# A change to a kernel

A Trainium2 kernel in raw Bass. Each change is traced through the code before it is run; then its result is given, and at the end why.

## The inputs

From the reference program:

~~~python
D_MODEL = 1024
BATCH = 1
SEQ = 256
DEPTH = 1
RET_HEADS = 4
RET_QK_DIM = 128
RET_V_DIM = 256
RET_CHUNK = 128
RET_QK_W = RET_HEADS * RET_QK_DIM
RET_V_W = RET_HEADS * RET_V_DIM
NA_HEADS = 8
NA_HEAD_DIM = 64
NA_W = NA_HEADS * NA_HEAD_DIM
GRID_W = 64
NA_WIN_ROWS = 8
NA_WIN_COLS = 16
NA_Q_BLOCK_COLS = 16
NA_K_BLOCK_COLS = 32
NA_REL_ROWS = 2 * NA_WIN_ROWS - 1
NA_REL_COLS = 2 * NA_WIN_COLS - 1
D_FF = 2816
RMS_EPS = 1e-6
ROPE_BASE = 10000.0
NEG_INF = -1e30
MIX_SPLITS = (RET_QK_W, RET_QK_W, RET_V_W, RET_V_W, NA_W, NA_W, NA_W, D_MODEL, D_MODEL)
MIX_IN_W = sum(MIX_SPLITS)
DEPTH_2 = 2
N_MIXERS = 2
N_MOBA_LAYERS = (DEPTH_2 + 1) // 2
N_DIFF_LAYERS = DEPTH_2 // 2
MOBA_HEAD_DIM = 64
MOBA_HEADS = D_MODEL // MOBA_HEAD_DIM
MOBA_BLOCK = 256
MOBA_TOPK = 3
MOBA_Q_CHUNK = 16
DIFF_HEAD_DIM = 64
DIFF_HEADS = D_MODEL // (2 * DIFF_HEAD_DIM)
DIFF_Q_BLOCK = 128
D_FF_2 = 4 * D_MODEL
ROPE_THETA = 500000.0
MOBA_ROT = MOBA_HEAD_DIM // 4
LN_EPS = 1e-5
def setup_inputs(seed=0):
    out = dict(first_inputs(seed))
    for name, value in second_inputs(seed + 1).items():
        if name != "x":
            out[name + "_2"] = value
    return out
def setup_inputs(seed=0):
    import zlib
    import numpy as np
    out = dict(_drawn_inputs(seed))
    spreads = {}
    factors = {'na_rel_bias': 8.0,
     'ffn2_post_norm': 3.357,
     'diff_lam_q1_2': 5.783,
     'diff_lam_k1_2': 4.168,
     'diff_lam_k2_2': 3.695,
     'diff_subln_g_2': 8.0}
    for name, (base, spread) in spreads.items():
        noise = np.random.default_rng([zlib.crc32(name.encode()), seed]).standard_normal(out[name].shape)
        drawn = base * np.exp(spread * noise) if base else spread * noise
        out[name] = __import__('jax').numpy.asarray(drawn.astype(out[name].dtype))
    for name, factor in factors.items():
        out[name] = (out[name] * factor).astype(out[name].dtype)
    return out
~~~

## The kernel

This version passes the check below. Parts that the changes do not touch are left out, as marked.

~~~python
from contextlib import ExitStack
import math
import numpy as np
import concourse.bass as bass
from concourse import mybir
ALU = mybir.AluOpType
ACT = mybir.ActivationFunctionType
AX = mybir.AxisListType
F32 = mybir.dt.float32
F32R = mybir.dt.float32r
U32 = mybir.dt.uint32
I32 = mybir.dt.int32
P = 128
SEQ = 256
NT = SEQ // P
D = 1024
KD = D // P
BANK = 512
D_FF = 2816
FF_B = 256
N_FF = D_FF // FF_B
D_MLP = 4096
MLP_B = 512
N_MLP = D_MLP // MLP_B
# ... lines 25 to 27 left out
UNIT = 2048
# ... lines 29 to 32 left out
NA_H, NA_D = 8, 64
# ... lines 34 to 38 left out
HD = 64
# ... lines 40 to 47 left out
N_MIX = len(MIX_BLOCKS)
QKV_BLOCKS = [("q", 0), ("k", 0), ("v", 0), ("q", 1), ("k", 1), ("v", 1)]
# ... lines 50 to 53 left out
U_MOBA = U_FFN2 + 3 * N_FF
U_MLP1 = U_MOBA + 2 * len(QKV_BLOCKS) + 4
U_DIFF = U_MLP1 + 4 * N_MLP
U_MLP2 = U_DIFF + 2 * len(QKV_BLOCKS) + 4
# ... lines 58 to 62 left out
PB_MIX, PB_MOBA = 0, N_MIX
PB_DIFF = N_MIX + len(QKV_BLOCKS)
S_FFN1, S_MIX, S_FFN2, S_MOBA, S_MLP1, S_DIFF, S_MLP2 = range(7)
LAST_UNIT = {S_FFN1: U_MIX - 1, S_MIX: U_FFN2 - 1, S_FFN2: U_MOBA - 1, S_MOBA: U_MLP1 - 1, S_MLP1: U_DIFF - 1,
             S_DIFF: U_MLP2 - 1, S_MLP2: N_UNITS - 1}
CH_NA, CH_RET, CH_MERGED, CH_MOBA_O, CH_DIFF_O = 0, 4, 12, 20, 28
RMS_STAGES, LN_STAGES = (S_FFN1, S_MIX, S_FFN2), (S_MOBA, S_MLP1, S_DIFF)
BY_UNIT = (S_MIX, S_MOBA, S_DIFF)
LATE = (S_MLP1, S_MLP2)
ROOTED = (S_MOBA, S_MLP1, S_DIFF, S_MLP2)
PARTS_BEFORE = {S_FFN1: 0, S_MIX: 3, S_FFN2: 5, S_MOBA: 8, S_MLP1: 10, S_DIFF: 13, S_MLP2: 15}
OUT_BANK = {S_FFN1: 0, S_MIX: 4, S_FFN2: 0, S_MOBA: 4, S_MLP1: 0, S_DIFF: 4, S_MLP2: 0}
# ... lines 75 to 86 left out
def by_pairs(b, t, h):
    return h == 0 and (1 <= b and t == 0 or b == S_DIFF)
def pair_no(b, t):
    return b + (b > S_DIFF) + t
# ... lines 91 to 117 left out
        self.sem, self.n = sem, 0
# ... lines 119 to 123 left out
def two_blocks_kernel(nc, d, out):
    with ExitStack() as ctx:
        def sb(name, shape, dt=F32):
            return ctx.enter_context(nc.sbuf_tensor(name, shape, dt))
        def sem(name):
            return ctx.enter_context(nc.semaphore(name))
# ... lines 130 to 165 left out
        rstd = sb("rstd", [P, NT])
        sq_x = sb("sq_x", [P, NT])
        rstd_x = sb("rstd_x", [P, NT])
        newton = sb("newton", [P, 4, 4 * NT])
        moments = sb("moments", [P, NT, 2])
        head_sq = sb("head_sq", [P, 4, NT])
        head_rstd = sb("head_rstd", [P, 4 * NT])
        head_eps = sb("head_eps", [P, 4, NT])
        head_root = sb("head_root", [P, 2, 2 * NT])
        shift = sb("shift", [P, NT])
        top = sb("top", [P, 2, 2, NT])
        total = sb("total", [P, 4, 4])
        inv = sb("inv", [P, 4])
# ... lines 179 to 184 stand in the diff
            return ps[:, b * BANK:(b + n) * BANK]
        def part(off, n, t=None):
            v = area[:, off:off + n]
            return v if t is None else v.rearrange("p (t n) -> p t n", t=t)
# ... lines 189 to 201 stand in the diff
        stage = [part(7168, 1024, NT), part(8192, 1024, NT)]
        bias = [part(10240, 512, NT), part(10752, 512, NT)]
        scr = [part(11264 + 512 * i, 512) for i in range(5)]
        ret_probs, decays = scr[0:2], scr[2:4]
        decay_tmp = scr[4]
        na_scores, na_probs, na_probsT = scr[0], scr[1:3], scr[3:5]
        q2T = [part(0, 1024, 4), part(1024, 1024, 4)]
        k2T = [part(2048, 1024, 4), part(3072, 1024, 4)]
        v2 = part(4096, 2048, NT)
        stage2 = [part(6144, 1024, NT), part(7168, 1024, NT)]
        o2 = part(8192, 2048, NT)
        probs = [part(10240, 768), part(11008, 768)]
        moba_probsT = part(11776, 768)
        probs_w, diff_probsT = part(11776, 384), part(12160, 384)
        rope2_t = [part(12544 + 128 * i, 128, NT) for i in range(4)]
        causal = part(13056, 3 * P)
        rot2 = part(13440, 4 * 8 * ROT).rearrange("p (c t n) -> p c t n", c=2, t=NT)
        vec_rows, later_rows, adab_rows = area[0:32, 0:P], area[0:64, 4608:4608 + P], area[0:96, 4608 + P:4608 + 2 * P]
        rel = area[0:REL_USED * NA_H, 11264 - P:11264]
# ... lines 221 to 225 left out
        turned_lo, turned_sum, turned_sq = part(0, 512, 2), part(512, 512, 2), part(1024, 512, 2)
# ... lines 227 to 229 left out
        row_ffn = part(12288, D)
        lam_in, lam_prod = part(4096, 4 * HD, 4), part(4096 + 4 * HD, HD)
        ada_mlp = part(4096, 2 * UNIT)
        squares_of = aux[:, 3584:4096].rearrange("p (t n) -> p t n", t=NT)
        quarter_f32 = [aux[:, 3072:3584], aux[:, 3584:4096]]
        sq_dump = part(0, 4 * BANK, 4)
# ... lines 236 to 242 left out
        sq_done = sem("sq_done")
        shift_done = sem("shift_done")
        x_quarter, z_quarter = sem("x_quarter"), sem("z_quarter")
        xT_done, xT_out, xT_lo_done = sem("xT_done"), sem("xT_out"), sem("xT_lo_done")
        var_done, root_done = sem("var_done"), sem("root_done")
        xT_pair, xT_lo_pair = sem("xT_pair"), sem("xT_lo_pair")
        z_half, xT_half = sem("z_half"), sem("xT_half")
        third_part_taken = sem("third_part_taken")
        xT_hi_pair, xT_hi_done = sem("xT_hi_pair"), sem("xT_hi_done")
        norm_in, norm_root = sem("norm_in"), sem("norm_root")
        chunksT = sem("chunksT")
        ch_act, ch_lo = sem("ch_act"), sem("ch_lo")
        x_new = sem("x_new")
# ... lines 256 to 261 stand in the diff
        vec_step, pool_step = sem("vec_step"), sem("pool_step")
        ld_ident, ld_x = sem("ld_ident"), [[sem(f"ld_x{t}{h}") for h in range(2)] for t in range(NT)]
        table_zero, still_zero = sem("table_zero"), sem("still_zero")
        first_landed, first_hi, first_lo = sem("first_landed"), sem("first_hi"), sem("first_lo")
        first_x, first_x_hi = sem("first_x"), sem("first_x_hi")
        ld_gain = sem("ld_gain")
        ld_vec, ld_vec2, ld_const, ld_row, ld_tab = sem("ld_vec"), sem("ld_vec2"), sem("ld_const"), sem("ld_row"), sem("ld_tab")
        vecT, vec_out, c_done = sem("vecT"), sem("vec_out"), sem("c_done")
        small_exp, small_in = sem("small_exp"), sem("small_in")
        exponent_done, decay_done = sem("exponent_done"), sem("decay_done")
        ret_s, ret_p, ret_y, ret_sq, ret_out = (sem("ret_" + n) for n in ("scores", "probs", "sums", "squares", "out"))
        gate_rg, gated, half_merged, merged = sem("gate_rg"), sem("gated"), sem("half_merged"), sem("merged")
        rel_zero, rel_in, rel_out, bias_in = (sem(n) for n in ("rel_zero", "rel_in", "rel_out", "bias_in"))
# ... lines 275 to 293 left out
        def out_part(s, t, n):
            return bank(OUT_BANK[s] + 2 * t + n)
# ... lines 296 to 302 left out
        def _(sp):
# ... lines 304 to 404 left out
            qkv_out(U_MOBA, d["moba_w_in_2"][0], d["moba_w_out_2"][0])
            mlp(U_MLP1, 0)
            qkv_out(U_DIFF, d["diff_w_in_2"][0], d["diff_w_out_2"][0])
# ... lines 408 to 423 left out
        def _(pe):
# ... lines 425 to 430 left out
            def in_unit(u, lhs, c0, banks, first, last, ch=None, part=False, tiles=range(NT), middle=None):
# ... lines 432 to 434 left out
                for t in tiles:
                    for k in range(4):
# ... lines 437 to 441 left out
                        mm = three(bank(banks[t]), lhs[0][:, c, tile(t)], lhs[1][:, c, tile(t)], rhi[:, k, :],
# ... lines 443 to 445 left out
                    elif part:
                        mm.then_inc(part_done, 1)
            def down_part(u, h, c0, t, n, first, last):
                rhi = hi_w[:, ring_slot(u), :].rearrange("p (k n) -> p k n", k=2)
                rlo = lo_w[:, ring_slot(u), :].rearrange("p (k n) -> p k n", k=2)
                for k in range(2):
                    mm = three(bank(2 * t + n), h[0][:, h[2] + c0 + k, tile(t)], h[1][:, h[2] + c0 + k, tile(t)],
# ... lines 453 to 486 left out
            def x_quarter_T(b, t, h, src):
# ... lines 488 to 491 left out
                else:
                    pe.wait_ge(z_quarter, quarter(b - 1 - S_MOBA, t, h))
# ... lines 494 to 497 left out
            def entry_unit(u, b, t, block, half, between=None):
# ... lines 499 to 505 left out
                for k in range(4):
# ... lines 507 to 510 left out
                    mm = three(bank(4 + 2 * block + t), xT_hi[:, 4 * half + k, tile(t)], xT_lo[:, 4 * half + k, tile(t)],
# ... lines 512 to 514 left out
            def late_T(b, pair):
                if pair == 0:
                    pe.wait_ge(z_half, LATE.index(b) + 1)
                else:
                    pe.wait_ge(z_quarter, quarter(b - 1 - S_MOBA, 0, 0))
# ... lines 520 to 525 left out
            def by_high(u, t, k):
                c, rhi = 4 * u + k, opening_parts(u)[0]
                pe.matmul(bank(4 + t), xT_hi[:, c, tile(t)], rhi[:, k, :], start=c == 0, stop=False)
                pe.matmul(bank(4 + t), xT_lo[:, c, tile(t)], rhi[:, k, :], start=False, stop=False)
            def by_low(u, t, k):
                c, rlo = 4 * u + k, opening_parts(u)[1]
                return pe.matmul(bank(4 + t), xT_hi[:, c, tile(t)], rlo[:, k, :], start=False, stop=c == KD - 1)
# ... lines 533 to 589 left out
            def late_entry(u0, b):
# ... lines 591 to 593 left out
                def x_high(u, block, half, t, ks, parts=(0, 1)):
                    for k in ks:
                        for part in parts:
                            mm = pe.matmul(bank(4 + 2 * block + t), xT_hi[:, 4 * half + k, tile(t)], weights(u)[part][:, k, :],
                                           start=half == 0 and k == 0 and part == 0, stop=False)
                    return mm
                def x_low(u, block, half, t, ks):
                    for k in ks:
                        mm = pe.matmul(bank(4 + 2 * block + t), xT_lo[:, 4 * half + k, tile(t)], weights(u)[0][:, k, :],
# ... lines 603 to 640 left out
            def transposes(src, col0, n, off0):
                for c in range(n):
                    for t in range(NT):
                        off = off0 + c * SEQ + t * P
                        mm = pe.transpose(ps[:, off:off + P], src[:, t, col0 + c * P:col0 + (c + 1) * P], ident[:, :])
                return mm
# ... lines 647 to 659 left out
            def later_vectors_T():
                pe.wait_ge(ld_vec2, VEC_LOADS_2)
                off = 2 * BANK
                pe.transpose(ps[:, off:off + 64], later_rows[0:64, 0:P], ident[0:64, 0:64])
                pe.transpose(ps[:, off + P:off + P + 96], adab_rows[:, :], ident[0:96, 0:96]).then_inc(vecT, 1)
# ... lines 665 to 694 left out
            def mlp(s, u0, b0, t0):
                def up_turned(j):
# ... lines 697 to 704 left out
                    for f in range(2):
                        dst, cols = bank(pair + f), slice(f * P, (f + 1) * P)
# ... lines 707 to 736 left out
            def proj(u0, pb, b, half, tiles=range(NT)):
                if b >= 2 and half == 0 and 0 in tiles:
                    pe.wait_ge(proj_out, pb + b - 1)
# ... lines 740 to 746 left out
            idle_products(3)
            pe.wait_ge(ld_ident, 16)
            x_quarter_T(0, 0, 0, x)
            pe.wait_ge(ld_gain, 16)
            pe.transpose(ps[:, 2 * BANK:2 * BANK + KD], vec_rows[0:KD, :], ident[0:KD, 0:KD]).then_inc(vecT, 1)
            idle_products(3)
            first_unit()
            pe.wait_ge(ld_vec, VEC_LOADS)
            pe.transpose(ps[:, 3 * BANK:3 * BANK + 32], vec_rows[0:32, :], ident[0:32, 0:32]).then_inc(vecT, 1)
            second_unit()
            for t in range(NT):
                entry_unit(U_FFN1 + 2, 0, t, 1, 0)
# ... lines 759 to 776 stand in the diff
                    for m in range(NT):
                        off = (2 + h % 2) * BANK + t * RET_DV
                        mm = pe.matmul(ps[:, off:off + RET_DV],
                                       ret_probs[h % 2][:, m * SEQ + t * P:m * SEQ + (t + 1) * P],
# ... lines 781 to 787 stand in the diff
                for e in range(2):
# ... lines 789 to 795 stand in the diff
                pe.wait_ge(na_shares, h + 1)
                pe.wait_ge(ret_out, RET_H)
                if h >= 1:
                    pe.wait_ge(at_p, h)
                for m in range(NT):
                    for t in range(NT):
                        off = 2 * BANK + m * SEQ + t * P
                        src = na_probs[h % 2][:, t * SEQ + m * P:t * SEQ + (m + 1) * P]
                        mm = pe.transpose(ps[:, off:off + P], src, ident[:, :])
                mm.then_inc(at_t, 1)
            def na_outputs_of(pair):
                pe.wait_ge(at_p, 2 * pair + 2)
                pe.wait_ge(proj_out, PB_MIX + 7)
                pe.wait_ge(ch_lo, CH_NA + pair)
                for m in range(NT):
                    for e in range(2):
                        h = 2 * pair + e
                        mm = pe.matmul(ps[NA_D * e:NA_D * e + NA_D, 3 * BANK:3 * BANK + SEQ], nv[:, m, h * NA_D:(h + 1) * NA_D],
                                       na_probsT[e][:, m * SEQ:(m + 1) * SEQ], start=m == 0, stop=m == NT - 1)
                mm.then_inc(at_o, 2)
            for b in range(N_MIX):
                for half in range(2):
# ... lines 818 to 833 stand in the diff
                        ret_scores(slot - 8)
                    if 0 <= slot - 18 < NA_H and slot % 2 == 0:
                        na_outputs_of(slot // 2 - 9)
                    if 0 <= slot - 16 < NA_H:
                        na_weights_T(slot - 16)
                    if 0 <= slot - 14 < NA_H and slot % 2 == 0:
                        na_scores_of(slot // 2 - 7)
            pe.wait_ge(gated, 2)
            pe.wait_ge(at_p, NA_H)
            pe.wait_ge(ch_lo, CH_NA + 4)
            chunks_of(y_nat, 0, KD, 0)
            u = U_MIX + 2 * N_MIX
            for n in range(2):
                pe.wait_ge(proj_out, PB_MIX + N_MIX - 1 + n)
# ... lines 848 to 855 left out
            in_unit(u + 5, xT, 4, [2, 3], False, True)
            pe.wait_ge(half_merged, 2)
            pe.wait_ge(ch_lo, CH_MERGED + 4)
            in_unit(u + 6, hT, 0, [4, 6], True, False)
            pe.wait_ge(merged, 2)
            chunks_of(g_ret, BANK, 4, 0)
            for t in range(NT):
                in_unit(u + 7, hT, 0, [5, 7], True, False, tiles=[t])
                in_unit(u + 8, xT, 4, [4, 6], False, True, CH_MERGED, part=True, tiles=[t])
                if t == 1:
                    for h in range(2):
                        x_quarter_T(S_FFN2, 0, h, x)
                in_unit(u + 9, xT, 4, [5, 7], False, True, CH_MERGED, part=True, tiles=[t])
# ... lines 869 to 875 stand in the diff
                        pe.wait_ge(at_m, ab + 4)
                    transposes(stage2[n % 2], 0, 4, 0).then_inc(headT, 1)
                def scores(c):
                    half, j = c // 4, c % 4
                    pe.wait_ge(headT_out, hb + 2 * half + 2)
                    pe.wait_ge(at_m, ab + c)
                    for e in range(2):
                        row = slice(HD * e, HD * e + HD)
                        pe.matmul(ps[:, e * BANK:e * BANK + P], q2T[half][row, j, 0:P], k2T[half][row, j, 0:P],
                                  start=True, stop=True)
                        mm = pe.matmul(ps[:, e * BANK + P:e * BANK + 3 * P], q2T[half][row, j, P:SEQ],
                                       k2T[half][row, j, :], start=True, stop=True)
                    mm.then_inc(at_s, 1)
# ... lines 889 to 906 left out
                def outputs(c):
                    pe.wait_ge(at_p, ab + c + 1)
                    outputs_taken(c)
                    pe.wait_ge(proj_out, pb + 3 * (c // 4) + 3)
# ... lines 911 to 927 left out
                def outputs_T(pair):
                    pe.wait_ge(at_out, 2 * pair + 2)
                    pe.wait_ge(at_norm, NORMED[pair])
                    if pair < 2:
                        pe.wait_ge(proj_out, pb + 5)
# ... lines 933 to 942 left out
                def last_chunks(n, t, ks):
# ... lines 944 to 946 left out
                    for k in ks:
                        if t == 0:
                            pe.wait_ge(ch_lo, ch_o + 4 + k + 1)
                        mm = three(bank(4 + n + 2 * t), xT_hi[:, 4 + k, tile(t)], xT_lo[:, 4 + k, tile(t)],
# ... lines 951 to 957 left out
                for slot, between, events in DIFF_SLOTS if diff else MOBA_SLOTS:
                    if 3 <= slot < 14:
                        for t in range(NT):
                            if slot < 12:
                                proj(u0, pb, slot // 2, slot % 2, tiles=[t])
                            else:
# ... lines 964 to 966 left out
                                if slot == 12 and (t == 1 or not diff):
                                    pe.wait_ge(proj_out, pb + 5 + t)
# ... lines 969 to 976 left out
                            last_chunks(n, 0, range(4)).then_inc(part_done, 1)
                        last_chunks(0, 1, range(4)).then_inc(w_used, 1)
                        last_chunks(1, 1, (0, 1, 2))
                        late_T(s + 1, 0)
                        last_chunks(1, 1, (3,)).then_inc(w_used, 1)
                        late_T(s + 1, 1)
                    for event in events:
                        do[event[0]](int(event[1:]))
                    if slot == 3:
                        if not diff:
                            modulation_rows()
                        else:
# ... lines 989 to 997 stand in the diff
            def split_hi(u):
                if u >= N_UNITS:
                    return
                act.wait_ge(w_landed[ring_slot(u)], landed(u))
                act.activation(hi_w[:, ring_slot(u), :], w_raw[:, ring_slot(u), :], ACT.Copy).then_inc(w_hi, 1)
            def split_hi_half(u, h):
                cols = slice(h * UNIT // 2, (h + 1) * UNIT // 2)
                act.wait_ge(w_landed[ring_slot(u)], landed(u))
                ins = act.activation(hi_w[:, ring_slot(u), cols], w_raw[:, ring_slot(u), cols], ACT.Copy)
                if h == 1:
                    ins.then_inc(w_hi, 1)
            def chunk_his(first, n, off, dst, dst0, scale=None):
                for k in range(n):
                    act.wait_ge(chunksT, first + (k | 1) + 1 - (CH_RET + KD if first >= CH_DIFF_O else CH_RET))
# ... lines 1012 to 1014 left out
            def quarter_out(b, t, h, scale, offset=None):
# ... lines 1016 to 1019 left out
                for c in range(4):
                    k = 4 * h + c
                    src = bank(quarter_bank(b, t, h))[:, c * P:(c + 1) * P]
# ... lines 1023 to 1030 left out
            def late_pair(b, pair):
                scale, offset = aff_a[:, b - S_MOBA, :], aff_b[:, b - S_MOBA, :]
# ... lines 1033 to 1037 left out
                if pair == 0:
                    for c in range(2):
                        src = bank(chunk_bank(b, 0, 0, c))[:, c * P:(c + 1) * P]
# ... lines 1041 to 1043 left out
                for c in (2 * pair, 2 * pair + 1):
                    src = bank(chunk_bank(b, 0, 0, c))[:, c * P:(c + 1) * P]
# ... lines 1046 to 1051 left out
            def normalise(s, t):
                act.wait_ge(shift_done, 2 * (s - S_MOBA) + t + 1)
# ... lines 1054 to 1080 left out
            def after_ln(s, next_unit):
                b = s + 1
                scale, offset = aff_a[:, b - S_MOBA, :], aff_b[:, b - S_MOBA, :]
                root_of(s, 0)
                if b in LATE:
                    act.wait_ge(shift_done, 2 * (s - S_MOBA) + 1)
# ... lines 1087 to 1148 left out
            def mlp(u0, b0, t0):
                def activation(b, i):
# ... lines 1151 to 1154 left out
                    act.activation(act_s, bank(pair, 2).rearrange("p (t n) -> p t n", t=NT), ACT.Relu)\
                       .then_inc(act_done, 1)
                def hidden_hi(b, i):
# ... lines 1158 to 1160 left out
                    act.activation(hi[:, c0:c0 + 4, :], bank(pair, 2).rearrange("p (c n) -> p c n", c=4),
                                   ACT.Copy).then_inc(hidT_hi, 1)
                def low_part(j):
# ... lines 1164 to 1166 left out
                    pair = bank(4 + 2 * (j % 2), 2).rearrange("p (f s n) -> p f s n", f=2, s=2)
# ... lines 1168 to 1219 left out
            split_hi(2)
            for t in range(NT):
                x_squares(-1, t)
            for u in range(3, AHEAD):
                split_hi(u)
            act.wait_ge(vec_out, 2)
            act.activation(c_act[:, :], vec_cols[:, C_C:C_C + KD], ACT.Silu).then_inc(c_done, 1)
            swiglu(U_FFN1, B_FFN1, 1, small_vectors)
            after_rms(S_FFN1, U_MIX, vec_cols[:, C_MIX:C_MIX + KD])
            def mix_out(b):
                name, j = MIX_BLOCKS[b]
                act.wait_ge(w_used, U_MIX + 2 * b + 2)
# ... lines 1232 to 1238 stand in the diff
                    act.wait_ge(gated, 2)
                if name == "gn":
                    act.wait_ge(ret_y, RET_H)
                func = {"rg": ACT.Silu, "gr": ACT.Sigmoid, "gn": ACT.Sigmoid}.get(name, ACT.Copy)
                col = slice(j * BANK, (j + 1) * BANK)
                for t in range(NT):
                    dst = {"rq": stage[0][:, t, :], "rk": stage[1][:, t, :], "nq": stage[0][:, t, :],
                           "nk": stage[1][:, t, :], "rv": v_nat[:, t, col], "nv": nv[:, t, :],
                           "rg": silu_rg[j][:, t, :], "gr": g_ret[:, t, col], "gn": g_na[:, t, col]}[name]
                    ins = act.activation(dst, bank(4 + 2 * (b % 2) + t), func, scale=rstd_x[:, t:t + 1])
                ins.then_inc(proj_out, 1)
            u = U_MIX
            for slot in range(2 * N_MIX):
                if slot % 2 == 0 and slot >= 2:
                    mix_out(slot // 2 - 1)
                if 0 <= slot - 17 < NA_H:
# ... lines 1255 to 1258 left out
                    act.activation(na_probsT[h % 2], bank(2), ACT.Copy).then_inc(at_p, 1)
# ... lines 1260 to 1274 left out
                if 0 <= slot - 15 < NA_H:
# ... lines 1276 to 1284 left out
                if 0 <= slot - 19 < NA_H and slot % 2 == 1:
# ... lines 1286 to 1300 left out
            after_rms(S_FFN2, U_MOBA, aff_a[:, 0, :], aff_b[:, 0, :])
            def attention(u0, pb, hb, ab, ch_o, diff):
                def project_out(b):
# ... lines 1304 to 1306 left out
                    if name != "v" and j == 1:
                        act.wait_ge(headT, hb + n - 1)
                    for t in range(NT):
                        dst = v2[:, t, j * BANK:(j + 1) * BANK] if name == "v" else stage2[n % 2][:, t, :]
                        ins = act.activation(dst, bank(4 + 2 * (b % 2) + t), ACT.Copy)
                    ins.then_inc(proj_out, 1)
# ... lines 1313 to 1354 left out
                def last_heads_out():
                    act.wait_ge(headT, hb + 4)
                    act.wait_ge(headT_out, hb + 3)
                    act.activation(k2T[1], bank(0, 2).rearrange("p (c n) -> p c n", c=4), ACT.Copy).then_inc(headT_out, 1)
# ... lines 1359 to 1409 left out
                    pair_his(2)
                    pair_his(3)
                    split_hi(u0 + 18)
                else:
                    weights_out(5)
                    output_hi(4)
                    exps(7)
                    weights_out(6)
                    output_hi(5)
                    split_hi(u0 + 16)
                    weights_out(7)
                    output_hi(6)
                    split_hi(u0 + 17)
                    output_hi(7)
                    split_hi(u0 + 18)
                    act.activation(table_in[:, 2:3], table_in[:, 0:1], ACT.Sqrt)
            attention(U_MOBA, PB_MOBA, 4, NA_H, CH_MOBA_O, False)
            after_ln(S_MOBA, U_MLP1)
            mlp(U_MLP1, B_MLP1, T_MLP1)
            after_ln(S_MLP1, U_DIFF)
            attention(U_DIFF, PB_DIFF, 8, NA_H + 8, CH_DIFF_O, True)
            after_ln(S_DIFF, U_MLP2)
            mlp(U_MLP2, B_MLP2, T_MLP2)
            root_of(S_MLP2, 0)
            act.wait_ge(shift_done, NT * (S_MLP2 - S_MOBA) + 1)
            z = zt[:, 0, half_cols(1)]
            act.activation(z, z, ACT.Identity, scale=rstd[:, 0:1], bias=shift[:, 0:1]).then_inc(side_normed, 1)
            act.wait_ge(last_centre, 1)
            act.wait_ge(last_sum, 1)
            act.activation(sq_dump[:, 0, :], zt[:, 1, half_cols(1)], ACT.Square, scale=1.0 / 32.0, bias=last[:, 1:2],
                           accum_out=last[:, 5:6]).then_inc(last_squares, 1)
            act.wait_ge(last_var, 1)
            act.wait_ge(last_squares, 1)
            act.activation(root[:, 1:2], last[:, 6:7], ACT.Sqrt, scale=-1.0, bias=last[:, 5:6]).then_inc(last_root, 1)
        @block.vector
        def _(vec):
            steps = Steps(vec_step)
# ... lines 1447 to 1529 left out
            def rms_part(s, row, weight, t, n):
# ... lines 1531 to 1533 left out
                steps.inc(vec.scalar_tensor_tensor(out=zt[:, t, half_cols(n)], in0=out_part(s, t, n), scalar=weight,
                                                   in1=row[:, half_cols(n)], op0=ALU.mult, op1=ALU.mult))
# ... lines 1536 to 1545 left out
            def after_rms(s, next_unit, row, weight):
                b = s + 1
                rms_part(s, row, weight, 0, 0)
                rms_part(s, row, weight, 0, 1)
# ... lines 1550 to 1552 left out
                rms_part(s, row, weight, 1, 0)
                quarter_split(b, 0, 1)
                rms_part(s, row, weight, 1, 1)
# ... lines 1556 to 1561 left out
            def ln_gated(s, t, h):
                wait_part(vec, s, t, h)
                if (t, h) == (0, 0):
                    vec.wait_ge(ld_row, 16 * 3 * (s - S_MOBA + 2))
# ... lines 1566 to 1641 left out
            def x_update(s, t):
                vec.wait_ge(z_quarter, quarter(s - S_MOBA, t, 1))
# ... lines 1644 to 1702 left out
            def piece_half(p, half, buf):
                vec.wait_ge(mod_landed[half], 16 * p + 16)
                acc = piece_acc[:, 0, :]
                for k in range(4):
                    c = 4 * half + k
                    row = buf[:, half * UNIT + k * BANK:half * UNIT + (k + 1) * BANK]
                    if c == 0:
                        if p >= 1:
                            vec.wait_ge(piece_done, p)
                        ins = vec.tensor_scalar(acc, row, c_act[:, 0:1], None, ALU.mult)
                    else:
                        vec.wait_ge(mod_step, KD * p + c)
                        ins = vec.scalar_tensor_tensor(out=acc, in0=row, scalar=c_act[:, c:c + 1], in1=acc,
# ... lines 1716 to 1780 left out
            def mlp(u0, b0, t0, s_before, p0=None):
# ... lines 1782 to 1786 left out
                def turned_square(j):
                    pair = bank(4 + 2 * (j % 2), 2).rearrange("p (f s n) -> p f s n", f=2, s=2)
# ... lines 1789 to 1910 left out
            second = [bank(quarter_bank(0, 1, 0))[:, c * P:(c + 1) * P] for c in range(4)]
# ... lines 1912 to 1939 left out
            for slot in range(2 * N_MIX):
                if 0 <= slot - 15 < NA_H:
# ... lines 1942 to 1951 left out
                    then(vec.scalar_tensor_tensor(out=na_scores, in0=bank(h % 2), scalar=-NA_D ** -0.5,
# ... lines 1953 to 1956 left out
                if 0 <= slot - 16 < NA_H:
# ... lines 1958 to 1966 left out
                if slot in (2, 4):
                    n = slot // 2 - 1
                    vec.wait_ge(proj_out, PB_MIX + n + 1)
                    if n == 1:
                        vec.wait_ge(rot_done, 1)
                    for t in range(NT):
                        rows = stage[n][:, t, :].rearrange("p (h c n) -> p h c n", h=RET_H, c=2)
                        a, b = rows[:, :, 0, :], rows[:, :, 1, :]
                        cos, sin = (rot1[:, i, t, :].unsqueeze(1).broadcast_to([P, RET_H, 64]) for i in range(2))
                        tm = [rope1_t[i].rearrange("p (h n) -> p h n", h=RET_H) for i in range(4)]
                        vec.tensor_tensor(tm[0], a, cos, ALU.mult)
                        vec.tensor_tensor(tm[1], b, sin, ALU.mult)
                        vec.tensor_tensor(tm[2], a, sin, ALU.mult)
                        then(vec.tensor_tensor(tm[3], b, cos, ALU.mult))
                        vec.tensor_tensor(a, tm[0], tm[1], ALU.subtract)
                        ins = vec.tensor_tensor(b, tm[2], tm[3], ALU.add)
# ... lines 1983 to 1993 stand in the diff
                    vec.wait_ge(decay_done, h + 1)
                    if h >= 2:
                        vec.wait_ge(ret_y, h - 1)
                    vec.scalar_tensor_tensor(out=ret_probs[h % 2], in0=bank(h % 2), scalar=RET_DK ** -0.5,
                                             in1=decays[h % 2], op0=ALU.mult, op1=ALU.mult).then_inc(ret_p, 1)
                if slot in (5, 6, 10, 11):
                    h = (5, 6, 10, 11).index(slot)
                    if h >= 2:
                        vec.wait_ge(ret_p, h - 1)
                    then(vec.tensor_scalar(decay_tmp, relu_t[0], decay[:, h:h + 1], None, ALU.mult))
                    vec.scalar_tensor_tensor(out=decays[h % 2], in0=relu_t[1], scalar=decay[:, RET_H + h:RET_H + h + 1],
                                             in1=decay_tmp, op0=ALU.mult, op1=ALU.add).then_inc(exponent_done, 1)
                if 0 <= slot - 11 < RET_H:
# ... lines 2007 to 2014 left out
                if slot in (16, 18):
                    j = slot // 2 - 8
                    vec.wait_ge(proj_out, PB_MIX + 8 + j)
# ... lines 2018 to 2020 left out
                if 0 <= slot - 19 < NA_H and slot % 2 == 1:
# ... lines 2022 to 2026 left out
            def both(first):
                return bank(first, 2).rearrange("p (t n) -> p t n", t=NT)
# ... lines 2029 to 2032 left out
            for n in range(2):
                vec.wait_ge(w_used, u + n + 1)
                vec.wait_ge(proj_out, PB_MIX + N_MIX)
# ... lines 2036 to 2046 left out
            split_lo(u + 4 + AHEAD)
            chunk_los(CH_MERGED, 4, lambda k: 6 * BANK + k * SEQ, hT_hi, hT_lo, 0)
            split_lo(u + 5 + AHEAD)
            merge(1)
            split_lo(u + 6 + AHEAD)
            chunk_los(CH_MERGED + 4, 4, lambda k: k * SEQ, xT_hi, xT_lo, 4)
            split_lo(u + 7 + AHEAD)
            after_rms(S_MIX, U_FFN2, row_a, 1.0)
            swiglu(U_FFN2, B_FFN2, 0, PIECES[0], PIECES[1], sums=first_modulation)
            after_rms(S_FFN2, U_MOBA, row_ffn, 0.5)
            def attention(u0, pb, hb, ab, ch_o, diff):
                def rotate(n):
                    buf = stage2[n % 2]
# ... lines 2060 to 2066 stand in the diff
                    tm = [r.rearrange("p t (h n) -> p t h n", n=ROT) for r in rope2_t]
                    vec.tensor_tensor(tm[0], a, cos, ALU.mult)
                    vec.tensor_tensor(tm[1], b, sin, ALU.mult)
                    vec.tensor_tensor(tm[2], a, sin, ALU.mult)
                    then(vec.tensor_tensor(tm[3], b, cos, ALU.mult))
                    vec.tensor_tensor(a, tm[0], tm[1], ALU.subtract)
                    vec.tensor_tensor(b, tm[2], tm[3], ALU.add).then_inc(rot_done, 1)
                def heads_out(n):
                    vec.wait_ge(headT, hb + n + 1)
                    dst = [q2T[0], k2T[0], q2T[1], k2T[1]][n]
                    vec.tensor_copy(dst, bank(0, 2).rearrange("p (c n) -> p c n", c=4)).then_inc(headT_out, 1)
                def scores(c):
                    vec.wait_ge(at_s, ab + c + 1)
# ... lines 2080 to 2085 left out
                    for e in range(2):
                        for t, cols in enumerate([slice(0, P), slice(P, 3 * P)]):
                            ins = vec.tensor_tensor_reduce(
                                out=probs[c % 2][:, e * 3 * P:(e + 1) * 3 * P][:, cols], in0=bank(e)[:, cols],
# ... lines 2090 to 2226 left out
                else:
                    scores(4)
                    shares(4)
                    scores(5)
                    split_lo(u0 + 15)
                    scores(6)
                    shares(5)
                    outputs(4)
                    shares(6)
                    scores(7)
                    shares(7)
                    outputs(5)
                    split_lo(u0 + 16)
                    outputs(6)
                    split_lo(u0 + 17)
                    outputs(7)
            attention(U_MOBA, PB_MOBA, 4, NA_H, CH_MOBA_O, False)
            after_ln(S_MOBA, U_MLP1)
            mlp(U_MLP1, B_MLP1, T_MLP1, S_MOBA, PIECES[0] + PIECES[1])
            after_ln(S_MLP1, U_DIFF)
            attention(U_DIFF, PB_DIFF, 8, NA_H + 8, CH_DIFF_O, True)
            after_ln(S_DIFF, U_MLP2)
            mlp(U_MLP2, B_MLP2, T_MLP2, S_DIFF)
            finish()
        @block.gpsimd
        def _(pool):
            def vector(dst, src):
                pool.dma_start(dst, src).then_inc(ld_vec2, 16)
            pool.memset(rel[:, :], 0.0).then_inc(rel_zero, 1)
            pool.wait_ge(first_landed, 32)
            for col, name in ((C_MIX, "mix_pre_norm"), (C_F2, "ffn2_pre_norm"), (C_C, "c_2")):
                pool.dma_start(vec_rows[col:col + KD, :], d[name].rearrange("o (k p) -> (o k) p", p=P)).then_inc(ld_vec, 16)
            def const(dst, src):
                pool.dma_start(dst, src).then_inc(ld_const, 16)
            def row(dst, src):
                pool.dma_start(dst, src.to_broadcast([P, D])).then_inc(ld_row, 16)
            ada = [d["ada_w_2"][layer].rearrange("(k p) n -> p k n", p=P) for layer in range(2)]
# ... lines 2264 to 2285 left out
            row(row_ffn, d["ffn1_post_norm"])
# ... lines 2287 to 2289 left out
            for h in range(NA_H):
                pool.dma_start(rel[h * REL_USED:(h + 1) * REL_USED, pad:pad + REL_C],
                               d["na_rel_bias"][0, h, 8 - GRID_R:7 + GRID_R, :]).then_inc(rel_in, 16)
            pool.wait_ge(rel_in, 16 * NA_H)
            pool.dma_start(rel_dram.rearrange("r (q c) -> r q c", c=P),
                           rel.unsqueeze(1).broadcast_to([REL_USED * NA_H, GRID, P])).then_inc(rel_out, 16)
            pool.wait_ge(rel_out, 16)
            def bias_of(h):
                if h >= 2:
                    pool.wait_ge(at_m, h - 1)
                for r in range(GRID_R):
                    src = bass.AP(tensor=rel_dram.tensor, offset=(h * REL_USED + GRID_R - 1 - r) * GRID * P + GRID - 1,
                                  ap=[[P - 1, GRID], [GRID * P, GRID_R], [1, GRID]])
                    rows = slice((r % 2) * GRID, (r % 2 + 1) * GRID)
                    dst = bias[h % 2][rows, r // 2, :].rearrange("p (k c) -> p k c", c=GRID)
                    pool.dma_start(dst, src).then_inc(bias_in, 16)
                pool.wait_ge(bias_in, 64 * (h + 1))
            pool.wait_ge(mod_step, KD * PIECES[0])
            row(row_a, d["mix_post_norm"])
# ... lines 2309 to 2315 stand in the diff
            pool.wait_ge(xT_lo_done, quarter(S_FFN2, 1, 1))
            modulation(PIECES[0], PIECES[1], aux)
            pool.wait_ge(x_quarter, quarter(S_FFN2, 1, 1))
            pool.dma_start(causal, d["causal"]).then_inc(ld_tab, 16)
            pool.dma_start(rot2.rearrange("p c t n -> p (c t n)"), d["rot2"]).then_inc(ld_tab, 16)
            pool.wait_ge(mod_row, 1)
            pool.dma_start(mod_dram[0:64, :], mod_rows[0:64, :]).then_inc(mod_st, 16)
            pool.wait_ge(mod_st, 16)
            for n, s in enumerate((S_MOBA, S_MLP1, S_DIFF, S_MLP2)):
                layer, j = n // 2, n % 2
                r0 = 48 * layer + 24 * j + 16
                row(row_a, mod_dram[r0:r0 + KD, :].rearrange("k p -> (k p)").unsqueeze(0))
                row(row_g, d["ln_g_2"][layer, j:j + 1, :])
                row(row_b, d["ln_b_2"][layer, j:j + 1, :])
                if s == S_MLP2:
                    continue
                if s == S_MOBA:
# ... lines 2333 to 2340 left out
            pool.wait_ge(ld_row, 16 * 3 * (S_MLP2 - S_MOBA + 2))
# ... lines 2342 to 2367 left out
def kernel(**inputs):
# ... lines 2369 to 2372 left out
    for name, value in {**inputs, **_tables()}.items():
        a = np.ascontiguousarray(value)
        arrays[f"in_{name}"] = a
        aps[name] = nc.dram_tensor(f"in_{name}", a.shape, mybir.dt.from_np(a.dtype), kind="ExternalInput").ap()
    out = nc.dram_tensor("out_0", (1, SEQ, D), F32, kind="ExternalOutput").ap()
    two_blocks_kernel(nc, aps, out)
    return run(nc, [arrays], core_ids=[0]).results[0]["out_0"]
~~~

## The check

Each version is built for the chip and then run in the instruction-level simulator with its race detector on. The run must end, and the outputs must be finite and agree with the reference within bounds. A version can fail by a data race, a semaphore race, a deadlock, NaN or inf, wrong values, a read of memory that it has not written, or a refusal by the build. The simulator fills memory that was never written with NaN and refuses most reads of bytes that still belong to an earlier tile.

## Change 1, to the kernel above

~~~diff
--- before.py
+++ after.py
@@ -179,6 +179,7 @@
         bst = sb("bst", [P, NT, 2, 6])
         last = sb("last", [P, 8])
         rel_dram = nc.dram_tensor("rel_scratch", (REL_USED * NA_H, GRID * P), F32, kind="Internal").ap()
+        head_dram = nc.dram_tensor("head_scratch", (4, P, 1024), F32, kind="Internal").ap()
         mod_dram = nc.dram_tensor("mod_scratch", (96, P), F32, kind="Internal").ap()
         ps = ctx.enter_context(nc.psum_tensor("ps", [P, 8 * BANK], F32))
         def bank(b, n=1):
@@ -189,13 +190,12 @@
         act_s = part(0, NT * MLP_B, NT)
         hid = part(1024, NT * MLP_B, NT)
         zt = part(2048, NT * D, NT)
-        qT = part(0, 1024, 4)
-        kT = part(1024, 1024, 4)
+        mix_heads = [part(off, 1024) for off in (0, 1024, 4096, 5120)]
+        qT, kT, nqT, nkT = [v.rearrange("p (n c t) -> p c t n", c=4, t=NT) for v in mix_heads]
+        turned = part(9216, 1024)
         g_ret = part(0, 2048, NT)
         v_nat = part(2048, 2048, NT)
         g_na = v_nat
-        nqT = part(4096, 1024, 4)
-        nkT = part(5120, 1024, 4)
         nv = part(6144, 1024, NT)
         y_nat = part(7168, 2048, NT)
         silu_rg = [part(0, 1024, NT), part(1024, 1024, NT)]
@@ -256,6 +256,7 @@
         xsq_done, rstd_x_done = sem("xsq_done"), sem("rstd_x_done")
         proj_out = sem("proj_out")
         rot_done, headT, headT_out = sem("rot_done"), sem("headT"), sem("headT_out")
+        head_turned, head_saved, head_landed = sem("head_turned"), sem("head_saved"), sem("head_landed")
         mod_landed = [sem("mod_landed0"), sem("mod_landed1")]
         mod_step = sem("mod_step")
         piece_done, mod_sums = sem("piece_done"), sem("mod_sums")
@@ -759,18 +760,17 @@
             swiglu(S_FFN1, U_FFN1, B_FFN1, None)
             entry(U_MIX, S_MIX, x)
             def ret_scores(h):
-                pe.wait_ge(headT_out, 3)
+                pe.wait_ge(head_landed, 2 * 64)
                 if h >= 2:
                     pe.wait_ge(ret_p, h - 1)
                 for m in range(NT):
                     off = (h % 2) * BANK + m * SEQ
-                    mm = pe.matmul(ps[:, off:off + SEQ], kT[:, h, m * P:(m + 1) * P], qT[:, h, :],
+                    mm = pe.matmul(ps[:, off:off + SEQ], kT[:, h, m], qT[:, h],
                                    start=True, stop=True)
                 mm.then_inc(ret_s, 1)
             def ret_outputs(h):
                 pe.wait_ge(ret_p, h + 1)
                 pe.wait_ge(proj_out, PB_MIX + 5 + h // 2)
-                pe.wait_ge(headT_out, 4)
                 if h >= 2:
                     pe.wait_ge(ret_out, h - 1)
                 for t in range(NT):
@@ -781,7 +781,7 @@
                                        v_nat[:, m, h * RET_DV:(h + 1) * RET_DV], start=m == 0, stop=m == NT - 1)
                 mm.then_inc(ret_y, 1)
             def na_scores_of(pair):
-                pe.wait_ge(headT_out, 4)
+                pe.wait_ge(head_landed, 4 * 64)
                 pe.wait_ge(ret_p, RET_H)
                 if pair >= 1:
                     pe.wait_ge(at_m, 2 * pair)
@@ -789,7 +789,7 @@
                     row = slice(NA_D * e, NA_D * e + NA_D)
                     for t in range(NT):
                         off = e * BANK + t * SEQ
-                        mm = pe.matmul(ps[:, off:off + SEQ], nqT[row, pair, t * P:(t + 1) * P], nkT[row, pair, :],
+                        mm = pe.matmul(ps[:, off:off + SEQ], nqT[row, pair, t], nkT[row, pair],
                                        start=True, stop=True)
                 mm.then_inc(at_s, 2)
             def na_weights_T(h):
@@ -818,16 +818,9 @@
                     slot = 2 * b + half
                     if slot >= 3:
                         proj(U_MIX, PB_MIX, b, half)
-                    if half == 1 and 1 <= b <= 4:
-                        n = b - 1
-                        if n < 2:
-                            pe.wait_ge(rot_done, n + 1)
-                        else:
-                            pe.wait_ge(proj_out, PB_MIX + n + 1)
-                            pe.wait_ge(headT_out, n - 1)
-                        transposes(stage[n % 2], 0, 4, 2 * (n % 2) * BANK).then_inc(headT, 1)
-                        if n == 0:
-                            later_vectors_T()
+                    if slot == 3:
+                        pe.wait_ge(rot_done, 1)
+                        later_vectors_T()
                     if 0 <= slot - 10 < RET_H:
                         ret_outputs(slot - 10)
                     if 0 <= slot - 8 < RET_H:
@@ -869,7 +862,7 @@
             swiglu(S_FFN2, U_FFN2, B_FFN2, x, (0, PIECES_A))
             def attention(s, u0, pb, hb, ab, ch_o, diff):
                 def heads_T(n):
-                    pe.wait_ge(rot_done, hb - 2 + n + 1)
+                    pe.wait_ge(rot_done, hb + 2 + n + 1)
                     if n >= 1:
                         pe.wait_ge(headT_out, hb + n)
                     if n >= 2:
@@ -989,9 +982,9 @@
                             quadrant_sums(PIECES_A, N_PIECE - PIECES_A, 3)
                     if slot == 5 and diff:
                         modulation_rows_2()
-            attention(S_MOBA, U_MOBA, PB_MOBA, 4, NA_H, CH_MOBA_O, False)
+            attention(S_MOBA, U_MOBA, PB_MOBA, 0, NA_H, CH_MOBA_O, False)
             mlp(S_MLP1, U_MLP1, B_MLP1, T_MLP1)
-            attention(S_DIFF, U_DIFF, PB_DIFF, 8, NA_H + 8, CH_DIFF_O, True)
+            attention(S_DIFF, U_DIFF, PB_DIFF, 4, NA_H + 8, CH_DIFF_O, True)
             mlp(S_MLP2, U_MLP2, B_MLP2, T_MLP2)
         @block.scalar
         def _(act):
@@ -1232,7 +1225,7 @@
                 if b == 0:
                     act.wait_ge(rstd_x_done, 2)
                 if b in (2, 3):
-                    act.wait_ge(headT, b - 1)
+                    act.wait_ge(head_turned, b - 1)
                 if name == "rg" and j == 0:
                     act.wait_ge(ret_s, RET_H)
                 if name == "gr":
@@ -1983,11 +1976,15 @@
                         if t == 0:
                             then(ins)
                     ins.then_inc(rot_done, 1)
-                if slot in (4, 6, 8, 10):
-                    n = slot // 2 - 2
-                    vec.wait_ge(headT, n + 1)
-                    vec.tensor_copy([qT, kT, nqT, nkT][n], bank(2 * (n % 2), 2).rearrange("p (c n) -> p c n", c=4))\
-                       .then_inc(headT_out, 1)
+                if slot in (2, 4, 6, 8):
+                    n = slot // 2 - 1
+                    vec.wait_ge(proj_out, PB_MIX + n + 1)
+                    if n < 2:
+                        vec.wait_ge(rot_done, n + 1)
+                    if n >= 1:
+                        vec.wait_ge(head_saved, 16 * n)
+                    vec.transpose(turned.rearrange("p (b j c t) -> p t c b j", b=4, j=32, c=4),
+                                  stage[n % 2].rearrange("p t (c b i) -> p t c b i", b=4, i=32)).then_inc(head_turned, 1)
                 if 0 <= slot - 9 < RET_H:
                     h = slot - 9
                     vec.wait_ge(ret_s, h + 1)
@@ -2060,7 +2057,7 @@
                     vec.wait_ge(proj_out, pb + 3 * (n // 2) + n % 2 + 1)
                     if n == 0:
                         vec.wait_ge(ld_tab, 16 * 5)
-                    vec.wait_ge(rot_done, hb - 2 + n)
+                    vec.wait_ge(rot_done, hb + 2 + n)
                     rows = buf.rearrange("p t (h n) -> p t h n", n=HD)
                     a, b = rows[:, :, :, 0:ROT], rows[:, :, :, ROT:2 * ROT]
                     cos, sin = (rot2[:, i, :, :].rearrange("p t (h n) -> p t h n", n=ROT) for i in range(2))
@@ -2309,7 +2306,17 @@
             for i in range(2):
                 pool.dma_start(relu_t[i], d["relu_t"][i]).then_inc(ld_tab, 16)
             pool.dma_start(rot1.rearrange("p c t n -> p (c t n)"), d["rot1"]).then_inc(ld_tab, 16)
-            for h in range(NA_H):
+            for h in range(2):
+                bias_of(h)
+            for n in range(4):
+                pool.wait_ge(head_turned, n + 1)
+                pool.dma_start(head_dram[n], turned).then_inc(head_saved, 16)
+                pool.wait_ge(head_saved, 16 * (n + 1))
+                rows_of = head_dram[n].rearrange("(a i) (b r) -> b i a r", a=4, b=4)
+                for b in range(4):
+                    dst = mix_heads[n][32 * b:32 * b + 32, :].rearrange("p (a r) -> p a r", a=4)
+                    pool.dma_start(dst, rows_of[b]).then_inc(head_landed, 16)
+            for h in range(2, NA_H):
                 bias_of(h)
             pool.wait_ge(x_quarter, quarter(S_MIX, 1, 1))
             row(row_ffn, d["ffn2_post_norm"])
~~~

### Trace

1. The hunks in order.
 - Memory: DRAM `head_scratch` (4, 128, 1024). `mix_heads` at columns 0, 1024, 4096 and 5120, viewed as `p c t n`. `turned` at 9216 to 10240.
 - Semaphores: `head_turned`, `head_saved`, `head_landed`.
 - PE mix: `ret_scores` waits `head_landed` 128, `na_scores_of` waits 256, `ret_outputs` loses `headT_out` 4. The four PE transposes and their `headT` increments go. `later_vectors_T` stays at slot 3 behind `rot_done` 1.
 - PE attention: the `rot_done` offset becomes `hb + 2`, and the `hb` arguments change from 4 and 8 to 0 and 4.
 - ACT: blocks 2 and 3 wait on `head_turned`.
 - Vector: the four copies with `headT_out` increments go; four 32x32 transposes at slots 2, 4, 6, 8 come in. `rotate` waits `hb + 2 + n`.
 - Pool: two biases, four save/load rounds, then biases 2 to 7.

2. Is the new layout the same matrix? The VectorE transpose works in 32x32 blocks, so `turned[32a+i, (b j c t)]` holds `stage[32a+j, t, c, b, i]`. Row block b is then loaded with `b i a r`, r = (j c t), into partitions 32b..32b+31. Column (a j c t) read as `(n c t)` gives n = 32a+j. Thus `kT[:, h, m]` is [128 features, 128 tokens] at step 8, and `qT[:, h]` is [128, 2, 128], 256 columns in token order. `nqT[row, pair, t]` picks 64 partitions of chunk `pair`. The values agree with the old form.

3. Operand legality. The transpose output has four free dimensions, t (step 1), c (2), b (256), j (8); the input folds further. Both lie in SBUF, and the Trainium skill's SBUF page describes an operand as a 4-D set of step and count pairs. The load destinations keep partitions in dim 0 only. The skill does not say what the builder's transpose method checks on operand rank.

4. Stage reuse. Slot 2 rotates `stage[0]` (`rot_done` 1), then waits `proj_out` PB_MIX+1 and `rot_done` 1, and transposes. ACT block 2 overwrites `stage[0]` after `head_turned` 1, block 3 overwrites `stage[1]` after 2. Slots 6 and 8 wait `proj_out` +3 and +4. Each write of `turned` by n >= 1 waits `head_saved` 16n, so 16, 32, 48. These handovers are closed.

5. Is 9216 to 10240 free? `stage` and `y_nat` end at 9216, `bias` begins at 10240. The place of `rope1_t` is left out; it holds 4 x 256 columns. If it lay there, the slot 4 rotation would write under the save of n = 0. Lines 227 to 229 are not shown, so this stays unsettled.

6. Do the loads overwrite live rows? `later_rows` and `adab_rows` lie at 4608 to 4864, inside `nqT`. PE reads them at slot 3. Load n = 2 needs `head_turned` 3, hence `proj_out` +3, hence PE's block 2 in slots 4 and 5, which follow. Since MATMULs complete in program order, the read is done. `silu_rg` over `qT` and `kT` still waits `ret_s` RET_H.

7. DRAM ordering: the pool waits `head_saved` 16(n+1) before reading `head_dram[n]`, which is the completion-semaphore wait that the skill's DMA page asks for. Pool progress is also sound: biases 0 and 1 need no `at_m`, and biases 2 onward come after the heads, so `na_scores_of` can get its 256.

8. Can other increments meet `head_landed` 128? Each round adds 4 x 16 = 64. Before round 2's loads the pool waits `head_turned` 3 and `head_saved` 48. By contrast `bias_of` ends with its own `bias_in` wait. The rounds are separated by two slots of projection work.

9. Recount of `headT`. The mixer formerly gave 4 `headT` and 4 `headT_out`; now it gives none. `rot_done` still gets 2, from slots 2 and 4. PE's MOBA call now has `hb` = 0: `heads_T(0)` waits `rot_done` 0+2+0+1 = 3, the same number as before. Its DIFF call has `hb` = 4 and waits 7, also unchanged.

10. Do ACT and VectorE get the same arguments? The diff replaces only PE's two calls. On ACT, `attention(U_MOBA, PB_MOBA, 4, NA_H, CH_MOBA_O, False)` remains, and VectorE has the same line with 4. No hunk lies over them: the line offset stays at -7 across both ACT and early VectorE hunks, and -3 is seen at 2060 and again at 2309 before its additions.

11. VectorE with `hb` = 4: `rotate(0)` runs `vec.wait_ge(rot_done, hb + 2 + n)`, which is 6. The old wait was 4-2+0 = 2, just the mixer's total. At this point `rot_done` is 2. Its printed increments are the two in the mixer and the one at the end of `rotate` itself, on this same queue, after the wait. VectorE cannot pass.

12. The others follow. PE `heads_T(0)` needs `rot_done` 3, which only `rotate(0)` would supply. Even past that, `heads_out(0)` would wait `headT` 4+0+1 = 5, while PE has given 1 and its next `heads_T(1)` waits `headT_out` 1. ACT's `headT` waits are likewise 4 too high. The cycle has no exit on any schedule.

13. Ranking. The hang at the start of MOBA attention is certain: VectorE waits for `rot_done` 6 with 2 reached. The `rope1_t` overlap rests on an unseen line. The forecast is that the mixer finishes and the run then stops in a deadlock.

Verdict before the run: it deadlocks (chance of passing: 2 in 100).

### Result

The version deadlocked.

~~~text
DeadlockException: Deadlock detected!
simulate(): machine quiescent with 44 timeline(s) still parked — deadlock:
  core 0 I-11049: parked on SemWait { wait: SyncWait { sync_type: semaphore, id: 213, ant_name: Some("mod_row"), wait_mode: sem_ge_imm, wait_value: Some(1), wait_reg: None }, receive_overhead_ns: 8 }
  core 0 I-324: parked on SemWait { wait: SyncWait { sync_type: semaphore, id: 108, ant_name: Some("w_used"), wait_mode: sem_ge_imm, wait_value: Some(107), wait_reg: None }, receive_overhead_ns: 0 }
  core 0 I-3699: parked on SemWait { wait: SyncWait { sync_type: semaphore, id: 145, ant_name: Some("rot_done"), wait_mode: sem_ge_imm, wait_value: Some(3), wait_reg: None }, receive_overhead_ns: 29 }
[cut]
~~~

## Trying a fix

Steps 10 to 12 found this fault. The message's `rot_done` wait for 3 matches PE's `heads_T(0)`. VectorE, called with `hb` 4, awaits 6 and never rotates; the message is cut before that wait. ACT keeps the old counts too. A Pool wait on `head_landed` in each round is added also.

~~~diff
--- before.py
+++ after.py
@@ -1417,9 +1417,9 @@
                     split_hi(u0 + 18)
                     act.activation(table_in[:, 2:3], table_in[:, 0:1], ACT.Sqrt)
-            attention(U_MOBA, PB_MOBA, 4, NA_H, CH_MOBA_O, False)
+            attention(U_MOBA, PB_MOBA, 0, NA_H, CH_MOBA_O, False)
             after_ln(S_MOBA, U_MLP1)
             mlp(U_MLP1, B_MLP1, T_MLP1)
             after_ln(S_MLP1, U_DIFF)
-            attention(U_DIFF, PB_DIFF, 8, NA_H + 8, CH_DIFF_O, True)
+            attention(U_DIFF, PB_DIFF, 4, NA_H + 8, CH_DIFF_O, True)
             after_ln(S_DIFF, U_MLP2)
             mlp(U_MLP2, B_MLP2, T_MLP2)
@@ -2238,9 +2238,9 @@
                     split_lo(u0 + 17)
                     outputs(7)
-            attention(U_MOBA, PB_MOBA, 4, NA_H, CH_MOBA_O, False)
+            attention(U_MOBA, PB_MOBA, 0, NA_H, CH_MOBA_O, False)
             after_ln(S_MOBA, U_MLP1)
             mlp(U_MLP1, B_MLP1, T_MLP1, S_MOBA, PIECES[0] + PIECES[1])
             after_ln(S_MLP1, U_DIFF)
-            attention(U_DIFF, PB_DIFF, 8, NA_H + 8, CH_DIFF_O, True)
+            attention(U_DIFF, PB_DIFF, 4, NA_H + 8, CH_DIFF_O, True)
             after_ln(S_DIFF, U_MLP2)
             mlp(U_MLP2, B_MLP2, T_MLP2, S_DIFF)
@@ -2317,4 +2317,5 @@
                     dst = mix_heads[n][32 * b:32 * b + 32, :].rearrange("p (a r) -> p a r", a=4)
                     pool.dma_start(dst, rows_of[b]).then_inc(head_landed, 16)
+                pool.wait_ge(head_landed, 64 * (n + 1))
             for h in range(2, NA_H):
                 bias_of(h)
~~~

All three engines now start MOBA at `hb` 0 and DIFF at 4, so VectorE waits for 2 and PE for 3. The Pool wait of 64 per round orders each round's increments after the earlier ones and needs no later work. The main risk is a race in columns 9216 to 10240 if the unprinted `rope1_t` lies there, or a left-out absolute count. Chance of passing: 77 in 100.

The patched version passed the check.

The run confirms that the four corrected calls end the deadlock; the patched version was not run on a chip. The patch cures the fault. The `head_landed` hunk was not tested alone. Its wait after round 1 comes before the increments that the wait for 128 does not count. It adds more order than needed and gives up overlap of loads with the next save or bias. The forecast's `rope1_t` risk was a guess at unprinted lines.

## Why change 1 failed

The rule comes from the code: a wait above the total of increments that can precede it never ends. Before the change the mixer's own increments matched the base that all three engines passed, so the relative waits agreed. A chip would hang too (not run), because the Trainium skill's page on debugging hangs lists unsatisfiable semaphore waits as a cause.

The trace in hindsight. The forecast was right, by the real cause. Steps 10 and 11 decided it, and their counts hold when recounted.

Step 5 rested on the left-out place of `rope1_t`, and step 3 left the transpose operand's rank open. The patched version keeps both, so the build accepts the operand and the check reported no overlap.

Step 8's question stands apart from the deadlock. An increment that a wait did not count is safe when ordered after that wait or after the increments it counted. Round 2's loads were ordered after the increments it counted, through the wait for `head_saved` 48. The step's last clause, that two slots of projection work separate the rounds, rests on no wait: ACT's block 2 needs `head_turned` 1 only, so no printed line keeps that work behind round 1's save and loads. The patched version adds a wait for the counted ones themselves. On the chip, the skill's DMA page warns against DMAs in flight sharing one semaphore.

To carry over. When a change removes increments that a later phase counts from through a base argument, check that argument in the call on every engine, and put each engine's value into the rewritten wait.
